# A change to a kernel

A Trainium2 kernel in Tile. Each change is traced through the code before it is run; then its result is given, and at the end why.

## The inputs

From the reference program:

~~~python
D_MODEL = 1024
BATCH = 1
SEQ = 256
DEPTH = 1
GRID_W = 64
DA_HEADS = 4
DA_HEAD_DIM = 64
DA_V_DIM = 2 * DA_HEAD_DIM
DA_WIDTH = DA_HEADS * DA_V_DIM
Q_BLOCK = 128
ROPE_THETA = 10000.0
NA_HEADS = 8
NA_HEAD_DIM = 64
NA_WIDTH = NA_HEADS * NA_HEAD_DIM
NA_KH_MAX = 8
NA_KW = 16
N_BRANCHES = 2
IN_COLS = 3 * DA_WIDTH + 3 * NA_WIDTH + N_BRANCHES * D_MODEL
IN_SPLITS = (DA_WIDTH, 2 * DA_WIDTH, 3 * DA_WIDTH,
             3 * DA_WIDTH + NA_WIDTH, 3 * DA_WIDTH + 2 * NA_WIDTH,
             3 * DA_WIDTH + 3 * NA_WIDTH)
N_EXPERTS = 32
TOP_K = 4
D_EXPERT = 1024
SWIGLU_ALPHA = 1.702
SWIGLU_LIMIT = 7.0
MOE_BLOCK = 256
LN_EPS = 1e-5
RMS_EPS = 1e-5
DEEPNORM_ALPHA = (2 * DEPTH) ** 0.25
DEEPNORM_BETA = (8 * DEPTH) ** -0.25
kernel_name = "hybrid_diffattn_natten_moe_deepnorm"
_drawn_inputs = setup_inputs
def setup_inputs(seed: int = 0) -> dict:
    key = jax.random.key(seed)
    ks = jax.random.split(key, 24)
    L = DEPTH
    f32 = jnp.float32
    def nrm(k, shape, s):
        return jax.random.normal(k, shape, f32) * s
    col_scale = jnp.concatenate([
        jnp.ones((2 * DA_WIDTH,), f32), jnp.full((DA_WIDTH,), DEEPNORM_BETA, f32),
        jnp.ones((2 * NA_WIDTH,), f32), jnp.full((NA_WIDTH,), DEEPNORM_BETA, f32),
        jnp.ones((N_BRANCHES * D_MODEL,), f32)])
    return {
        "x": nrm(ks[0], (BATCH, SEQ, D_MODEL), 1.0),
        "w_in": nrm(ks[1], (L, D_MODEL, IN_COLS), D_MODEL ** -0.5) * col_scale,
        "b_in": nrm(ks[2], (L, IN_COLS), 0.02),
        "lambda_q1": nrm(ks[3], (L, DA_HEAD_DIM), 0.1),
        "lambda_k1": nrm(ks[4], (L, DA_HEAD_DIM), 0.1),
        "lambda_q2": nrm(ks[5], (L, DA_HEAD_DIM), 0.1),
        "lambda_k2": nrm(ks[6], (L, DA_HEAD_DIM), 0.1),
        "subln_g": 1.0 + nrm(ks[7], (L, DA_V_DIM), 0.02),
        "rpb": nrm(ks[8], (L, NA_HEADS, 2 * NA_KH_MAX - 1, 2 * NA_KW - 1), 0.02),
        "w_branch_da": nrm(ks[9], (L, DA_WIDTH, D_MODEL), DA_WIDTH ** -0.5),
        "w_branch_na": nrm(ks[10], (L, NA_WIDTH, D_MODEL), NA_WIDTH ** -0.5),
        "w_out": nrm(ks[11], (L, D_MODEL, D_MODEL), D_MODEL ** -0.5) * DEEPNORM_BETA,
        "ln1_g": 1.0 + nrm(ks[12], (L, D_MODEL), 0.02),
        "ln1_b": nrm(ks[13], (L, D_MODEL), 0.02),
        "w_router": nrm(ks[14], (L, D_MODEL, N_EXPERTS), D_MODEL ** -0.5),
        "b_router": nrm(ks[15], (L, N_EXPERTS), 0.01),
        "w_mlp1": nrm(ks[16], (L, N_EXPERTS, D_MODEL, 2 * D_EXPERT), D_MODEL ** -0.5),
        "b_mlp1": nrm(ks[17], (L, N_EXPERTS, 2 * D_EXPERT), 0.02),
        "w_mlp2": nrm(ks[18], (L, N_EXPERTS, D_EXPERT, D_MODEL), D_EXPERT ** -0.5) * DEEPNORM_BETA,
        "b_mlp2": nrm(ks[19], (L, N_EXPERTS, D_MODEL), 0.02),
        "ln2_g": 1.0 + nrm(ks[20], (L, D_MODEL), 0.02),
        "ln2_b": nrm(ks[21], (L, D_MODEL), 0.02),
    }
def setup_inputs(seed=0):
    import zlib
    import numpy as np
    out = dict(_drawn_inputs(seed))
    spreads = {}
    factors = {'lambda_q1': 4.462,
     'lambda_k1': 3.372,
     'lambda_q2': 47.733,
     'subln_g': 4.156,
     'rpb': 48.772,
     'b_router': 3.014,
     'b_mlp1': 8.0,
     'b_mlp2': 6.504,
     'ln2_g': 8.718,
     'ln2_b': 8.107}
    for name, (base, spread) in spreads.items():
        noise = np.random.default_rng([zlib.crc32(name.encode()), seed]).standard_normal(out[name].shape)
        drawn = base * np.exp(spread * noise) if base else spread * noise
        out[name] = __import__('jax').numpy.asarray(drawn.astype(out[name].dtype))
    for name, factor in factors.items():
        out[name] = (out[name] * factor).astype(out[name].dtype)
    return out
~~~

## The kernel

This version passes the check below.

~~~python
import math
from contextlib import ExitStack
import concourse.bass as bass
import concourse.tile as tile
from concourse import mybir
from concourse._compat import with_exitstack
from concourse.masks import make_identity
F32 = mybir.dt.float32
F32R = mybir.dt.float32r
I32 = mybir.dt.int32
AF = mybir.ActivationFunctionType
ALU = mybir.AluOpType
AX = mybir.AxisListType
T = 256
D = 1024
NE = 32
CAP = 64
RING = 11
SPL = 4
AHEAD = (4, 7)
ALPHA = 2.0 ** 0.25
LN_EPS = 1e-5
LAM_INIT = 0.8 - 0.6 * math.exp(-0.3 * 0)
LIMIT = 7.0
SIG = 1.702
NEG = -1.0e30
@with_exitstack
def block_kernel(ctx: ExitStack, tc: tile.TileContext, x, xT, w_in, cols_in, b_v, lam_v,
                 rpbx, w_da, w_na, w_out, ln1_g, ln1_b, w_router, b_router,
                 w1, b1, w2, b2, ln2_g, ln2_b, consts, out):
    nc = tc.nc
    keep = ctx.enter_context(tc.tile_pool(name="keep", bufs=1))
    ringp = ctx.enter_context(tc.tile_pool(name="ring", bufs=RING))
    splp = ctx.enter_context(tc.tile_pool(name="spl", bufs=SPL))
    big = ctx.enter_context(tc.tile_pool(name="big", bufs=1))
    pp = ctx.enter_context(tc.tile_pool(name="pp", bufs=1, space=bass.MemoryType.PSUM))
    def act(o, i, f=AF.Copy, **kw):
        return nc.scalar.activation(o, i, f, **kw)
    def tt(o, a, b, op):
        return nc.vector.tensor_tensor(out=o, in0=a, in1=b, op=op)
    def bc(src, parts=128):
        n = src.shape[-1]
        return bass.AP(tensor=src.tensor, offset=src.offset, ap=[[0, parts], [1, n]])
    chunks = []
    for g in range(10):
        for s in range(2):
            chunks.append((w_in[s * 512:(s + 1) * 512, g * 512:(g + 1) * 512]
                           .rearrange("(k p) c -> p k c", p=128), 4))
    for half in range(2):
        for w in (w_da, w_na):
            chunks.append((w[:, half * 512:(half + 1) * 512].rearrange("(k p) c -> p k c", p=128), 4))
    for s in range(4):
        chunks.append((w_out[s * 256:(s + 1) * 256, :].rearrange("(k p) c -> p k c", p=128), 2))
    N1 = len(chunks)
    def m1c(e, c):
        return w1[e, c * 128:(c + 1) * 128, :].rearrange("(k p) c -> p k c", p=128), 1
    def m2c(e, c):
        return w2[e, c * 256:(c + 1) * 256, :].rearrange("(p k) c -> p k c", p=128), 2
    seq = []
    for e in range(NE + 1):
        if e < NE:
            seq += [("m1", e, c) for c in range(8)]
        if e:
            seq += [("m2", e - 1, c) for c in range(4)]
    for kind, e, c in seq:
        chunks.append((m1c if kind == "m1" else m2c)(e, c))
    NCH = len(chunks)
    ring = {}
    EXTRA = tuple(N1 + j for j in AHEAD)
    queue = [i for i in range(NCH) if i not in EXTRA]
    home = {}
    def spl_tile():
        return splp.tile([128, 2048], F32, name="ring2", tag="sp")
    def an_tile():
        return big.tile([128, 2048], F32, name="ring3", tag="an")
    def ring_tile():
        return ringp.tile([128, 2048], F32, name="ring")
    def feed(where=ring_tile, i=None, eng=nc.sync):
        if i is None:
            if not queue:
                return
            i = queue.pop(0)
        src, k = chunks[i]
        t = where()
        v = t.rearrange("p (k c) -> p k c", k=k)
        if i == 0:
            for j in range(4):
                eng.dma_start(v[:, j], src[:, j])
                load_x(j)
        elif i < 3:
            for j in range(2):
                eng.dma_start(v[:, 2 * j:2 * j + 2], src[:, 2 * j:2 * j + 2])
        else:
            eng.dma_start(v, src)
        ring[i] = t
        home[i] = where
    def refill(i):
        if i not in EXTRA:
            feed(home[i])
    parts = {}
    def split_tile():
        t = splp.tile([128, 2, 1024], F32R, name="sp", tag="sp")
        return t[:, 0], t[:, 1]
    def split(i):
        if i < N1 and (i, 0) not in parts:
            for u in range(2):
                s = ring[i][:, u * 1024:(u + 1) * 1024]
                ws = split_tile()
                act(ws[0], s)
                tt(ws[1], s, ws[0].bitcast(F32), ALU.subtract)
                k = chunks[i][1] // 2
                parts[i, u] = [w.rearrange("p (k c) -> p k c", k=k) for w in ws]
    def wsplit(i):
        k = chunks[i][1] // 2
        p = [parts.pop((i, u)) for u in range(2)]
        return [lambda r, cols=slice(None), n=n: p[r // k][n][:, r % k, cols] for n in range(2)]
    ident = keep.tile([128, 128], F32, name="ident")
    lstrict = keep.tile([128, 128], F32, name="lstrict")
    ones = keep.tile([128, 128], F32, name="ones")
    eps = keep.tile([128, 1], F32, name="eps")
    warm = keep.tile([128, 1], F32, name="warm")
    maskM = keep.tile([128, 2, NE], F32, name="maskM")
    gates = keep.tile([128, 2, NE], F32, name="gates")
    posm = keep.tile([128, 2, NE], F32, name="posm")
    most = keep.tile([1, 1], I32, name="most")
    wr = keep.tile([128, 8, NE], F32, name="wr")
    br = keep.tile([NE, 2], F32, name="br")
    make_identity(nc, ident)
    nc.vector.memset(ones, 1.0)
    nc.vector.memset(eps, LN_EPS)
    act(warm, eps, AF.Exp)
    nc.gpsimd.affine_select(out=lstrict, in_=ones, compare_op=ALU.is_gt, fill=0.0, base=0,
                            pattern=[[1, 128]], channel_multiplier=-1)
    def preload(f, after):
        act(warm[0:1], after, f, scale=0.0, bias=eps[0:1])
    after = {}
    def at(key, f, *a):
        after.setdefault(key, []).append((f, a))
    def run_after(key):
        for f, a in after.pop(key, ()):
            f(*a)
    p1_scope = ctx.enter_context(ExitStack())
    p1 = p1_scope.enter_context(tc.tile_pool(name="p1", bufs=1))
    xTt = big.tile([128, 8, T], F32, name="xTt", tag="an")
    col = keep.tile([128, 57], F32, name="col")
    binT, gcol, g1col, b1col = col[:, 0:40], col[:, 40:41], col[:, 41:49], col[:, 49:57]
    cst = p1.tile([128, 2 * T + 64], F32, name="cst")
    cs = cst[:, 0:2 * T].rearrange("p (a t) -> p a t", a=2)
    msk = cst[:, 2 * T:]
    lamt = p1.tile([128, 4, 64], F32, name="lamt")
    def load_x(q):
        nc.sync.dma_start(xTt[:, 2 * q:2 * q + 2],
                          xT[256 * q:256 * q + 256, :].rearrange("(k p) t -> p k t", p=128))
    p = pp.tile([128, 512], F32, name="tp", bufs=1)
    for j in range(10):
        nc.tensor.matmul(p[:, 0:128], lhsT=ones, rhs=ones, start=True, stop=True)
    bv = [p1.tile([128, 1, 512], F32, name="bv", tag="nb", bufs=3) for j in range(2)]
    for i in range(RING):
        feed()
        if i == 2:
            nc.sync.dma_start(col, cols_in)
            nc.sync.dma_start(cst, consts)
        if i == 4:
            nc.sync.dma_start(lamt.rearrange("p a b -> p (a b)"), bc(lam_v))
            for j in range(2):
                nc.sync.dma_start(bv[j][:, 0], bc(b_v[j]))
    XH = big.tile([128, 8, T], F32R, name="XH", tag="xh")
    XL = big.tile([128, 8, T], F32R, name="XL", tag="xl")
    w0 = [[w.rearrange("p (k c) -> p k c", k=2) for w in split_tile()] for u in range(2)]
    for j in range(4):
        u, r = divmod(j, 2)
        v = ring[0][:, j * 512:(j + 1) * 512]
        parts[0, u] = w0[u]
        act(w0[u][0][:, r], v)
        tt(w0[u][1][:, r], v, w0[u][0][:, r].bitcast(F32), ALU.subtract)
        s = slice(2 * j, 2 * j + 2)
        act(XH[:, s], xTt[:, s])
        tt(XL[:, s], xTt[:, s], XH[:, s].bitcast(F32), ALU.subtract)
    nlam = p1.tile([128, 1], F32, name="nlam")
    lt = p1.tile([128, 2, 64], F32, name="lt")
    ls = p1.tile([128, 2], F32, name="ls")
    def neg_lam():
        tt(lt[:, 0], lamt[:, 0], lamt[:, 1], ALU.mult)
        tt(lt[:, 1], lamt[:, 2], lamt[:, 3], ALU.mult)
        nc.vector.tensor_reduce(out=ls, in_=lt, axis=AX.X, op=ALU.add)
        act(ls, ls, AF.Exp)
        tt(nlam, ls[:, 1:2], ls[:, 0:1], ALU.subtract)
        nc.vector.tensor_scalar(nlam, nlam, -LAM_INIT, None, op0=ALU.add)
        nc.vector.tensor_scalar(gcol, gcol, 1.0 - LAM_INIT, None, op0=ALU.mult)
    qk_da = big.tile([128, 8, T], F32, name="qk_da", tag="qkd")
    qk_na = big.tile([128, 8, T], F32, name="qk_na", tag="qkn")
    vt = [big.tile([128, 2, 512], F32, name=f"v{j}") for j in range(2)]
    pj = {}
    def proj_t(i):
        g, s = divmod(i, 2)
        wh, wl = wsplit(i)
        if s == 0:
            pj[g] = pp.tile([128, 4, T], F32, name="pj", bufs=2)
        for k in range(4):
            kk = s * 4 + k
            for c in range(4):
                cc = slice(c * 128, (c + 1) * 128)
                for j, (a, b) in enumerate(((wh, XH), (wl, XH), (wh, XL))):
                    nc.tensor.matmul(pj[g][:, c], lhsT=a(k, cc), rhs=b[:, kk],
                                     start=(kk == 0 and j == 0 and c % 2 == 0),
                                     stop=(kk == 7 and j == 2), skip_group_check=True)
    def proj_v(i):
        g, s = divmod(i, 2)
        wh, wl = wsplit(i)
        if s == 0:
            pj[g] = pp.tile([128, 2, 512], F32, name="pj", bufs=2)
        for k in range(4):
            kk = s * 4 + k
            for h in range(2):
                hh = slice(h * 128, (h + 1) * 128)
                for j, (a, b) in enumerate(((XH, wh), (XH, wl), (XL, wh))):
                    nc.tensor.matmul(pj[g][:, h], lhsT=a[:, kk, hh], rhs=b(k),
                                     start=(kk == 0 and j == 0), stop=(kk == 7 and j == 2),
                                     skip_group_check=True)
    def evac_t(g, dst, f=AF.Identity):
        for c in range(4):
            act(dst[:, c], pj[g][:, c], f, bias=binT[:, 4 * g + c:4 * g + c + 1])
    def rope(dst, g):
        cb = cs[:, 0:1].to_broadcast([128, 2, T])
        for u in range(2):
            qb = p1.tile([128, 2, T], F32, name="qb", tag="pr", bufs=2)
            for c in range(2):
                act(qb[:, c], pj[g][:, 2 * u + c], AF.Identity,
                    bias=binT[:, 4 * g + 2 * u + c:4 * g + 2 * u + c + 1])
            tm = p1.tile([128, 2, T], F32, name="tm", tag="w", bufs=2)
            for r in range(4):
                a, b = 32 * r, 32 * (r ^ 1)
                tt(tm[b:b + 32], qb[a:a + 32], cs[a:a + 32, 1:2].to_broadcast([32, 2, T]), ALU.mult)
            d = dst[:, 2 * u:2 * u + 2]
            tt(d, qb, cb, ALU.mult)
            tt(d, d, tm, ALU.add)
    def evac_v(g, j):
        tt(vt[j], pj[g], bv[j].to_broadcast([128, 2, 512]), ALU.add)
    SC, W, WT = {}, {}, {}
    aTsq = big.tile([128, 2, 4, T], F32, name="aTsq", tag="nh")
    aT, sq = aTsq[:, 0], aTsq[:, 1]
    PV = {}
    def da_scores(h):
        for c in range(2):
            SC[h, c] = pp.tile([128, 2, T], F32, name="sc", bufs=2)
        for q in range(2):
            for c in range(2):
                cc = slice(c * 64, (c + 1) * 64)
                nc.tensor.matmul(SC[h, c][:, q], lhsT=qk_da[cc, h, q * 128:(q + 1) * 128],
                                 rhs=qk_da[cc, 4 + h, :], start=True, stop=True)
    def da_softmax(h):
        pr = {}
        sms = {}
        for c in range(2):
            sc = SC.pop((h, c))
            sm = sms[c] = p1.tile([128, 4, 2], F32, name="sm", bufs=4)
            nc.vector.tensor_reduce(out=sm[:, 0], in_=sc, axis=AX.X, op=ALU.max)
            nc.vector.tensor_scalar(sm[:, 1], sm[:, 0], -0.125, None, op0=ALU.mult)
            pr[c] = p1.tile([128, 2, T], F32, name="pr", bufs=2)
            for q in range(2):
                act(pr[c][:, q], sc[:, q], AF.Exp, bias=sm[:, 1, q:q + 1], scale=0.125,
                    accum_out=sm[:, 2, q:q + 1])
            nc.vector.reciprocal(out=sm[:, 3], in_=sm[:, 2])
        W[h] = p1.tile([128, 2, T], F32, name="w", bufs=2)
        for q in range(2):
            nc.vector.tensor_scalar(pr[1][:, q], pr[1][:, q], sms[1][:, 3, q:q + 1], nlam,
                                    op0=ALU.mult, op1=ALU.mult)
            nc.vector.scalar_tensor_tensor(out=W[h][:, q], in0=pr[0][:, q], scalar=sms[0][:, 3, q:q + 1],
                                           in1=pr[1][:, q], op0=ALU.mult, op1=ALU.add)
    def w_transpose(key):
        w = W.pop(key)
        tp = pp.tile([128, 2, T], F32, name="tp", bufs=1)
        for q in range(2):
            for k in range(2):
                nc.tensor.transpose(tp[:, k, q * 128:(q + 1) * 128], w[:, q, k * 128:(k + 1) * 128], ident)
        WT[key] = p1.tile([128, 2, T], F32, name="wt", bufs=2)
        act(WT[key], tp)
    def da_pv(h):
        wt = WT.pop(h)
        pv = pp.tile([128, T], F32, name="pv", bufs=1)
        for k in range(2):
            nc.tensor.matmul(pv, lhsT=vt[0][:, k, h * 128:(h + 1) * 128], rhs=wt[:, k],
                             start=(k == 0), stop=(k == 1))
        act(aT[:, h], pv)
        act(sq[:, h], aT[:, h], AF.Square)
    AA = big.tile([128, 2, 4, T], F32R, name="AA", tag="an")
    AH, AL = AA[:, 0], AA[:, 1]
    def da_norm(u):
        hh = slice(2 * u, 2 * u + 2)
        ms = pp.tile([128, 2, T], F32, name="tp", bufs=1)
        nc.tensor.matmul(ms, lhsT=ones, rhs=sq[:, hh], start=True, stop=True)
        rs = p1.tile([128, 2, T], F32, name="tm", tag="w", bufs=2)
        act(rs, ms, AF.Sqrt, scale=1.0 / 128.0, bias=eps)
        nc.vector.reciprocal(out=rs, in_=rs)
        nc.vector.scalar_tensor_tensor(out=rs, in0=aT[:, hh], scalar=gcol, in1=rs,
                                       op0=ALU.mult, op1=ALU.mult)
        act(AH[:, hh], rs)
        tt(AL[:, hh], rs, AH[:, hh].bitcast(F32), ALU.subtract)
    NB = {}
    def na_bias(h):
        NB[h] = p1.tile([128, 2, T], F32, name="nb", bufs=3)
        nc.sync.dma_start(NB[h], rpbx[h].rearrange("(q p) k -> p q k", p=128))
        v = NB[h].rearrange("p q (r c) -> p (q r) c", c=64)
        nc.gpsimd.tensor_tensor(out=v, in0=v, in1=msk[:, None, :].to_broadcast([128, 8, 64]), op=ALU.add)
    def na_scores(h):
        rr = slice((h % 2) * 64, (h % 2) * 64 + 64)
        SC["n", h] = pp.tile([128, 2, T], F32, name="sc", bufs=2)
        for q in range(2):
            nc.tensor.matmul(SC["n", h][:, q], lhsT=qk_na[rr, h // 2, q * 128:(q + 1) * 128],
                             rhs=qk_na[rr, 4 + h // 2, :], start=True, stop=True)
    def na_softmax(h):
        sc = SC.pop(("n", h))
        nb = NB.pop(h)
        s = p1.tile([128, 2, T], F32, name="pr", bufs=2)
        nc.vector.scalar_tensor_tensor(out=s, in0=sc, scalar=0.125, in1=nb, op0=ALU.mult, op1=ALU.add)
        sm = p1.tile([128, 4, 2], F32, name="sm", bufs=4)
        nc.vector.tensor_reduce(out=sm[:, 0], in_=s, axis=AX.X, op=ALU.max)
        nc.vector.tensor_scalar(sm[:, 1], sm[:, 0], -1.0, None, op0=ALU.mult)
        w = p1.tile([128, 2, T], F32, name="w", bufs=2)
        W["n", h] = w
        for q in range(2):
            act(w[:, q], s[:, q], AF.Exp, bias=sm[:, 1, q:q + 1], accum_out=sm[:, 2, q:q + 1])
        nc.vector.reciprocal(out=sm[:, 3], in_=sm[:, 2])
        for q in range(2):
            nc.vector.tensor_scalar(w[:, q], w[:, q], sm[:, 3, q:q + 1], None, op0=ALU.mult)
    NN = []
    def na_alloc():
        n = big.tile([128, 2, 4, T], F32R, name="NN", tag="nh")
        NN.extend((n[:, 0], n[:, 1]))
    def na_pv(h):
        wt = WT.pop(("n", h))
        r = (h % 2) * 64
        if h % 2 == 0:
            PV["n"] = pp.tile([128, T], F32, name="pv", bufs=1)
        pv = PV["n"]
        for k in range(2):
            nc.tensor.matmul(pv[r:r + 64], lhsT=vt[1][:, k, h * 64:(h + 1) * 64], rhs=wt[:, k],
                             start=(k == 0), stop=(k == 1), skip_group_check=True)
        if h % 2 == 1:
            act(NN[0][:, h // 2], pv)
            tt(NN[1][:, h // 2], pv, NN[0][:, h // 2].bitcast(F32), ALU.subtract)
    G = {}
    YB = {}
    MT = {}
    def gate_alloc(n):
        G[n] = big.tile([128, 8, T], F32, name="gate" + n, tag={"a": "qkd", "b": "qkn"}[n])
    def gate(n, g, half, f):
        evac_t(g, G[n][:, 4 * half:4 * half + 4], f)
    def branch(i):
        half, n = divmod(i - 20, 2)
        wh, wl = wsplit(i)
        h_, l_ = ((AH, AL), NN)[n]
        y = pp.tile([128, 4, T], F32, name="pj", bufs=2)
        YB[half, n] = y
        for c in range(4):
            cc = slice(c * 128, (c + 1) * 128)
            for k in range(4):
                for j, (a, b) in enumerate(((wh, h_), (wl, h_), (wh, l_))):
                    nc.tensor.matmul(y[:, c], lhsT=a(k, cc), rhs=b[:, k],
                                     start=(k == 0 and j == 0 and c % 2 == 0),
                                     stop=(k == 3 and j == 2), skip_group_check=True)
    def gate_a(half):
        y = YB[half, 0]
        for u in range(2):
            g = slice(4 * half + 2 * u, 4 * half + 2 * u + 2)
            tt(G["a"][:, g], G["a"][:, g], y[:, 2 * u:2 * u + 2], ALU.mult)
    def merge(half):
        y = YB[half, 1]
        if half == 0:
            MT["h"] = big.tile([128, 8, T], F32R, name="MH", tag="xh")
            MT["l"] = big.tile([128, 8, T], F32R, name="ML", tag="xl")
        gb = G["b"]
        for u in range(2):
            g = slice(4 * half + 2 * u, 4 * half + 2 * u + 2)
            tt(gb[:, g], gb[:, g], y[:, 2 * u:2 * u + 2], ALU.mult)
            tt(gb[:, g], gb[:, g], G["a"][:, g], ALU.add)
            act(MT["h"][:, g], gb[:, g])
            tt(MT["l"][:, g], gb[:, g], MT["h"][:, g].bitcast(F32), ALU.subtract)
    OUT = {}
    def outproj(steps):
        ws = {s: wsplit(24 + s) for s in steps}
        if 0 in steps:
            for t in range(2):
                for h in range(2):
                    nm = ("sc", "sc", "tp", "pv")[2 * t + h]
                    OUT[t, h] = pp.tile([128, 512], F32, name=nm, bufs=2 if nm == "sc" else 1)
        for t in range(2):
            tk = slice(t * 128, (t + 1) * 128)
            for h in range(2):
                hs = slice(h * 512, (h + 1) * 512)
                for s in steps:
                    wh, wl = ws[s]
                    for k in range(2):
                        kk = 2 * s + k
                        for j, (a, b) in enumerate(((MT["h"], wh), (MT["h"], wl), (MT["l"], wh))):
                            nc.tensor.matmul(OUT[t, h], lhsT=a[:, kk, tk], rhs=b(k, hs),
                                             start=(kk == 0 and j == 0), stop=(kk == 7 and j == 2),
                                             skip_group_check=True)
    late = {}
    def late_loads():
        late["x"] = big.tile([128, 2, D], F32, name="xres", tag="an")
        nc.sync.dma_start(late["x"], x.rearrange("(q p) d -> p q d", p=128))
        for nm, src in (("g", ln1_g), ("b", ln1_b)):
            late[nm] = big.tile([128, D], F32, name="ln" + nm, tag="v" + str(int(nm == "b")))
            nc.sync.dma_start(late[nm], bc(src))
    def router_loads():
        nc.sync.dma_start(wr, w_router.rearrange("(k p) e -> p k e", p=128))
        nc.sync.dma_start(br[:, 0:1], b_router.rearrange("(e o) -> e o", o=1))
    def router_fold():
        p = pp.tile([128, 512], F32, name="tp", bufs=1)
        for k in range(8):
            nc.tensor.matmul(p[:NE, 0:1], lhsT=wr[:, k], rhs=b1col[:, k:k + 1], start=(k == 0), stop=(k == 7))
        tt(br[:, 1:2], br[:, 0:1], p[:NE, 0:1], ALU.add)
        tt(wr, wr, g1col.rearrange("p (k o) -> p k o", o=1).to_broadcast([128, 8, NE]), ALU.mult)
    at(2, rope, qk_da[:, 0:4], 0)
    at(5, neg_lam)
    at(4, rope, qk_da[:, 4:8], 1)
    at(6, evac_v, 2, 0)
    for h in range(4):
        at(6 + h, da_scores, h)
        at(6 + h, da_softmax, h)
        at(7 + h, w_transpose, h)
        at(8 + h, da_pv, h)
    at(8, evac_t, 3, qk_na[:, 0:4])
    at(10, evac_t, 4, qk_na[:, 4:8])
    at(12, evac_v, 5, 1)
    at(12, da_norm, 0)
    at(12, da_norm, 1)
    at(12, na_alloc)
    for h, i in enumerate((11, 12, 13, 14, 14, 15, 16, 16)):
        at(i - 2, na_bias, h)
        at(i, na_scores, h)
        at(i, na_softmax, h)
        at(i + 1, w_transpose, ("n", h))
        at(i + 2, na_pv, h)
    at(13, gate_alloc, "a")
    at(14, gate, "a", 6, 0, AF.Identity)
    at(16, gate, "a", 7, 1, AF.Identity)
    at(17, gate_alloc, "b")
    at(18, lambda: act(G["a"], G["a"], AF.Sigmoid))
    at(18, gate, "b", 8, 0, AF.Sigmoid)
    at(20, gate, "b", 9, 1, AF.Sigmoid)
    at(21, gate_a, 0)
    at(21, merge, 0)
    at(23, gate_a, 1)
    at(23, merge, 1)
    at(20, router_loads)
    at(22, router_fold)
    at(23, late_loads)
    at(23, lambda: preload(AF.Sqrt, G["b"][0:1, 7, 0:1]))
    for i in range(N1):
        if i + 1 < N1:
            split(i + 1)
        if i < 20:
            (proj_v if i // 2 in (2, 5) else proj_t)(i)
        elif i < 24:
            branch(i)
        elif i < 26:
            outproj((i - 24,))
        elif i == 27:
            outproj((2, 3))
        refill(i)
        if i == N1 - 1:
            for j in range(SPL):
                feed(spl_tile)
        run_after(i)
        if i == 18:
            p1_scope.close()
            p2 = ctx.enter_context(tc.tile_pool(name="p2", bufs=1))
            extra_scope = ctx.enter_context(ExitStack())
            extra = extra_scope.enter_context(tc.tile_pool(name="extra", bufs=len(EXTRA)))
            for j in EXTRA:
                feed(lambda: extra.tile([128, 2048], F32, name="extra"), j, nc.gpsimd)
    slot = p2.tile([128, CAP], F32, name="slot")
    slotp = p2.tile([128, 1], F32, name="slotp")
    stack = p2.tile([128, NE], F32R, name="stack")
    for j in range(2):
        nc.gpsimd.iota(slotp[j * CAP:(j + 1) * CAP], pattern=[[0, 1]], base=1, channel_multiplier=1,
                       allow_small_or_imprecise_dtypes=True)
    for j in range(3):
        nc.vector.tensor_copy(stack[j * NE:(j + 1) * NE], ident[:NE, :NE])
    alid = p2.tile([128, 128], F32, name="alid")
    nc.gpsimd.iota(slot, pattern=[[1, CAP]], base=1, channel_multiplier=0,
                   allow_small_or_imprecise_dtypes=True)
    nc.gpsimd.tensor_scalar(alid, ident, ALPHA, None, op0=ALU.mult)
    order = ctx.enter_context(ExitStack())
    order.enter_context(tc.manual_schedule())
    xs1 = [big.tile([128, 2, D], F32R, name=f"x1{j}", tag=("qkd", "qkn")[j]) for j in range(2)]
    x1 = big.tile([128, 2, D], F32, name="x1", tag="nh")
    xn = late["x"]
    st = [keep.tile([128, 2, 6], F32, name="bnst", bufs=2) for t in range(2)]
    mv = [keep.tile([128, 4], F32, name="bnmv", bufs=2) for t in range(2)]
    def cut(h):
        return slice(h * 512, (h + 1) * 512)
    def residual(t, h):
        v = x1[:, t, cut(h)]
        nc.vector.scalar_tensor_tensor(out=v, in0=xn[:, t, cut(h)], scalar=ALPHA, in1=OUT[t, h],
                                       op0=ALU.mult, op1=ALU.add)
        nc.vector.bn_stats(out=st[t][:, h, :], in_=v)
    def normal(t):
        m = mv[t]
        nc.vector.bn_aggr(out=m[:, 0:2], in_=st[t])
        act(m[:, 2:3], m[:, 1:2], AF.Sqrt, bias=eps)
        nc.vector.reciprocal(out=m[:, 3:4], in_=m[:, 2:3])
        for h in range(2):
            nc.vector.tensor_scalar(xn[:, t, cut(h)], x1[:, t, cut(h)], m[:, 0:1], m[:, 3:4],
                                    op0=ALU.subtract, op1=ALU.mult)
    def affine(t, h, eng=nc.vector):
        v = x1[:, t, cut(h)]
        eng.tensor_tensor(out=v, in0=xn[:, t, cut(h)], in1=late["g"][:, cut(h)], op=ALU.mult)
        eng.tensor_tensor(out=v, in0=v, in1=late["b"][:, cut(h)], op=ALU.add)
    x1T = big.tile([128, 8, T], F32, name="x1T", tag="xh")
    lgs = {}
    def x1_high(t, h):
        act(xs1[0][:, t, cut(h)], x1[:, t, cut(h)])
    def x1_low(t, h):
        tt(xs1[1][:, t, cut(h)], x1[:, t, cut(h)], xs1[0][:, t, cut(h)].bitcast(F32), ALU.subtract)
    def turn(t):
        pt = [pp.tile([128, 4, 128], F32, name="sc", bufs=2) for u in range(2)]
        for u in range(2):
            for k in range(4):
                nc.tensor.transpose(pt[u][:, k], xn[:, t, (4 * u + k) * 128:(4 * u + k + 1) * 128], ident)
            act(x1T[:, 4 * u:4 * u + 4, t * 128:(t + 1) * 128], pt[u])
    def logits(t):
        pl = pp.tile([128, 512], F32, name="tp", bufs=1)
        for k in range(8):
            nc.tensor.matmul(pl[:NE, 0:128], lhsT=wr[:, k], rhs=x1T[:, k, t * 128:(t + 1) * 128],
                             start=(k == 0), stop=(k == 7))
        lt_ = keep.tile([NE, 128], F32, name="lgT", bufs=1)
        act(lt_, pl[:NE, 0:128], AF.Identity, bias=br[:, 1:2])
        lgs[t] = lt_
    def logits_rows(t):
        p = pp.tile([128, 512], F32, name="pv", bufs=1)
        nc.tensor.transpose(p[:, 0:NE], lgs[t], ident[:NE, :NE])
        lgs[t] = p
    def choose(t):
        pl = lgs[t][:, 0:NE]
        m8 = keep.tile([128, 8], F32, name="m8", bufs=2)
        nc.vector.max(out=m8, in_=pl)
        nm = keep.tile([128, 2], F32, name="nm", bufs=2)
        lr = keep.tile([128, NE], F32, name="lr", bufs=2)
        top = keep.tile([128, 8], F32, name="top", bufs=2)
        nc.vector.memset(top[:, 4:8], -3.0e38)
        nc.vector.tensor_copy(top[:, 0:4], m8[:, 0:4])
        nc.vector.match_replace(out=lr, in_to_replace=top, in_values=pl, imm_value=-3.4e38)
        tt(maskM[:, t], lr, pl, ALU.not_equal)
        lg = keep.tile([128, NE], F32, name="lg", bufs=2)
        nc.vector.tensor_copy(lg, pl)
        nc.vector.tensor_scalar(nm[:, 0:1], m8[:, 0:1], -1.0, None, op0=ALU.mult)
        lgs[t] = lg, nm
    PC = {}
    def count(t):
        PC[t] = pp.tile([128, 512], F32, name="sc", bufs=2)
        if t == 1:
            nc.tensor.matmul(PC[t][:, 0:NE], lhsT=ones, rhs=maskM[:, 0], start=True, stop=False)
        nc.tensor.matmul(PC[t][:, 0:NE], lhsT=lstrict, rhs=maskM[:, t], start=(t == 0), stop=True)
    def place(t):
        nc.vector.scalar_tensor_tensor(out=posm[:, t], in0=PC[t][:, 0:NE], scalar=1.0, in1=maskM[:, t],
                                       op0=ALU.add, op1=ALU.mult)
    def softmax_gates():
        for t in range(2):
            lg, nm = lgs[t]
            ex = keep.tile([128, NE], F32, name="ex", bufs=2)
            act(ex, lg, AF.Exp, bias=nm[:, 0:1])
            nc.vector.scalar_tensor_tensor(out=ex, in0=ex, scalar=1.0, in1=maskM[:, t], op0=ALU.mult,
                                           op1=ALU.mult, accum_out=nm[:, 1:2])
            nc.vector.reciprocal(out=nm[:, 1:2], in_=nm[:, 1:2])
            nc.vector.tensor_scalar(gates[:, t], ex, nm[:, 1:2], None, op0=ALU.mult)
            if t == 1:
                preload(AF.Sigmoid, ex[0:1, 0:1])
        pn = pp.tile([128, 512], F32, name="pv", bufs=1)
        for t in range(2):
            nc.tensor.matmul(pn[0:1, 0:NE], lhsT=ones[:, 0:1], rhs=maskM[:, t], start=(t == 0), stop=(t == 1))
        cmax = keep.tile([1, 1], F32, name="cmax")
        nc.vector.tensor_reduce(out=cmax, in_=pn[0:1, 0:NE], axis=AX.X, op=ALU.max)
        nc.vector.tensor_copy(most, cmax)
    P, XS, HP, HS, OP, AS, GT, GS = {}, {}, {}, {}, {}, {}, {}, {}
    def gather_alloc(g):
        P[g] = p2.tile([128, 2, 4, CAP], F32R, name="P", bufs=2)
        XS[g] = big.tile([128, 8, 4, CAP], F32, name="XS", tag=("xh", "xl")[g % 2])
    def pick(g, ts=slice(0, 2)):
        v = posm[:, ts, 4 * g:4 * g + 4].rearrange("p t (e o) -> p t e o", o=1)
        n = slot.rearrange("p (o u c) -> p o u c", o=1, u=1)
        shape = [128, v.shape[1], 4, CAP]
        return tt(P[g][:, ts], n.to_broadcast(shape), v.to_broadcast(shape), ALU.is_equal)
    def gather_mm(g, k):
        px = pp.tile([128, 4, CAP], F32, name="pv" if k % 2 else "tp", bufs=1)
        for j in range(2):
            for t in range(2):
                nc.tensor.matmul(px, lhsT=xs1[j][:, t, k * 128:(k + 1) * 128], rhs=P[g][:, t],
                                 start=(j + t == 0), stop=(j + t == 2))
        act(XS[g][:, k], px)
    rows = p2.tile([128, 512], F32R, name="rows")
    def token_rows():
        z = p2.tile([128, 2, 3, NE], F32, name="z")
        hi = z[:, :, 0].bitcast(F32R)
        nc.vector.tensor_copy(hi, gates)
        tt(z[:, :, 1], gates, z[:, :, 0], ALU.subtract)
        nc.vector.tensor_copy(z[:, :, 2], posm)
        nc.vector.memset(rows[0:64, 256:512].bitcast(F32), 0.0)
        nc.vector.memset(rows[64:96, 0:256].bitcast(F32), 0.0)
        return z
    def token_rows_turn(z):
        p = pp.tile([128, 2, 128], F32, name="pv", bufs=1)
        for t in range(2):
            nc.tensor.transpose(p[0:96, t], z[:, t].rearrange("p a e -> p (a e)"), ident)
        v = p.rearrange("p t n -> p (t n)")
        act(rows[0:64, 0:256], v[0:64])
        act(rows[64:96, 256:512], v[64:96])
    def onehot(e):
        p = pp.tile([128, 512], F32, name="pv", bufs=1)
        nc.tensor.matmul(p, lhsT=stack[0:96, e:e + 1].to_broadcast([96, 128]), rhs=rows[0:96], start=True, stop=True)
        GT[e] = p2b.tile([128, 256], F32R, name="GT", bufs=2)
        nc.vector.tensor_scalar(GT[e], p[:, 256:512], slotp[:, 0:1], None, op0=ALU.is_equal)
        GS[e] = keep.tile([128, 1], F32, name="GS", bufs=3)
        w = p2b.tile([128, 4 * CAP], F32, name="as", bufs=2)
        nc.vector.scalar_tensor_tensor(out=w, in0=GT[e].bitcast(F32), scalar=1.0, in1=p[:, 0:256], op0=ALU.mult,
                                       op1=ALU.mult, accum_out=GS[e])
    bT = []
    def bias_load():
        bT.append(big.tile([NE, 2048], F32, name="b1r", tag="xl"))
        nc.gpsimd.dma_start(bT[0], b1)
    def bias_turn():
        v = bT.pop().rearrange("e (h j p k s) -> e h s k j p", h=2, j=2, k=2, s=2)
        p = pp.tile([128, 2, 2, 2, 2, NE], F32, name="tp", bufs=1)
        for h in range(2):
            for s in range(2):
                for k in range(2):
                    for j in range(2):
                        nc.tensor.transpose(p[:, h, s, k, j], v[:, h, s, k, j], ident[:NE, :NE])
        bT.append(p2.tile([128, 2, 8, NE], F32, name="bT", bufs=1))
        act(bT[0], p.rearrange("p h s k j e -> p h (s k j) e"))
    def m1(i, e, c):
        if c == 0:
            for h in range(2):
                HP[h] = pp.tile([128, 512], F32, name="sc", bufs=2)
        for h in range(2):
            for j in range(2):
                n = h * 1024 + j * 512
                ins = nc.tensor.matmul(HP[h][j * CAP:(j + 1) * CAP], lhsT=XS[e // 4][:, c, e % 4],
                                       rhs=ring[i][:, n:n + 512], start=(c == 0), stop=(c == 7),
                                       skip_group_check=True)
        refill(i)
        if c == 7:
            HS[e] = big.tile([128, 2, 512], F32, name="hs", tag=f"v{e % 2}")
            act(HS[e][:, 0], HP[0])
            nc.vector.tensor_copy(HS[e][:, 1], HP[1])
        return ins
    def activate(e):
        AS[e] = p2b.tile([128, 4, 2, CAP], F32, name="AS", bufs=2)
        w = []
        for h in range(2):
            v = HS[e][:, h].rearrange("q (p k s) -> q s k p", k=2, s=2)
            p = pp.tile([128, 2, 2, 128], F32, name="sc", bufs=2)
            for s in range(2):
                for k in range(2):
                    nc.tensor.transpose(p[:, s, k], v[:, s, k], ident)
            gl = p2b.tile([128, 2, 4 * CAP], F32, name="gl", bufs=2)
            b = bT[0][:, h, :, e:e + 1].to_broadcast([128, 8, CAP])
            tt(gl.rearrange("p s (k c) -> p (s k) c", c=CAP), p.rearrange("p s k (j c) -> p (s k j) c", c=CAP), b,
               ALU.add)
            g, l = gl[:, 0], gl[:, 1]
            s = p2b.tile([128, 4 * CAP], F32, name="as", bufs=2)
            nc.vector.tensor_scalar(g, g, LIMIT, None, op0=ALU.min)
            act(s, g, AF.Sigmoid, scale=SIG)
            nc.vector.tensor_scalar(l, l, -LIMIT, LIMIT, op0=ALU.max, op1=ALU.min)
            w.append((g, l, s))
        for h in range(2):
            g, l, s = w[h]
            nc.vector.scalar_tensor_tensor(out=g, in0=l, scalar=1.0, in1=g, op0=ALU.add, op1=ALU.mult)
            a = AS[e][:, 2 * h:2 * h + 2].rearrange("p j k c -> p k j c")
            tt(a, g.rearrange("p (k j c) -> p k j c", k=2, j=2), s.rearrange("p (k j c) -> p k j c", k=2, j=2),
               ALU.mult)
        if e == NE - 1:
            preload(AF.Sqrt, s[0:1, 0:1])
    def m2(i, e, c):
        if c == 0:
            OP[e] = pp.tile([128, 512], F32, name="tp", bufs=1)
        for k in range(2):
            for j in range(2):
                n = k * 1024 + j * 512
                nc.tensor.matmul(OP[e][j * CAP:(j + 1) * CAP], lhsT=AS[e][:, c, k], rhs=ring[i][:, n:n + 512],
                                 start=(c + k == 0), stop=(c == 3 and k == 1), skip_group_check=True)
        refill(i)
        if c == 3:
            gate_o(e)
    OHL = {}
    def gate_o(e):
        oh = p2b.tile([128, 512], F32R, name="oh", bufs=1)
        ol = p2b.tile([128, 512], F32R, name="ol", bufs=1)
        act(oh, OP[e], scale=GS[e])
        nc.vector.scalar_tensor_tensor(out=ol, in0=OP[e], scalar=GS[e], in1=oh.bitcast(F32),
                                       op0=ALU.mult, op1=ALU.subtract)
        OHL[e] = oh, ol
    def combine(e):
        for w in OHL[e]:
            for t in range(2):
                for j in range(2):
                    r = slice(j * CAP, (j + 1) * CAP)
                    nc.tensor.matmul(Y[t][:, j], lhsT=GT[e][r, t * 128:(t + 1) * 128], rhs=w[r], start=False, stop=False,
                                     skip_group_check=True)
    def y_start(t, h):
        nc.tensor.matmul(Y[t][:, h], lhsT=alid, rhs=x1[:, t, cut(h)], start=True, stop=False, skip_group_check=True)
    yb = []
    def y_bias_load():
        yb.append(big.tile([64, D], F32, name="b2t", tag="v1"))
        for j in range(2):
            nc.gpsimd.dma_start(yb[0][j * NE:(j + 1) * NE], b2)
    def y_bias(h):
        bh = p2b.tile([64, 512], F32R, name="bh", tag="oh", bufs=1)
        bl = p2b.tile([64, 512], F32R, name="bl", tag="ol", bufs=1)
        act(bh, yb[0][:, cut(h)])
        tt(bl, yb[0][:, cut(h)], bh.bitcast(F32), ALU.subtract)
        for t in range(2):
            for w in bh, bl:
                nc.tensor.matmul(Y[t][:, h], lhsT=rows[0:64, t * 128:(t + 1) * 128], rhs=w, start=False, stop=False,
                                 skip_group_check=True)
    lnt = [None]
    def load_ln2():
        lnt[0] = big.tile([128, 2, D], F32, name="ln2", tag="nh")
        for j, src in enumerate((ln2_g, ln2_b)):
            nc.gpsimd.dma_start(lnt[0][0:1, j], bc(src, 1))
    def spread_ln2(j, h):
        p = pp.tile([128, 512], F32, name="pv", bufs=1)
        nc.tensor.matmul(p, lhsT=ones[0:1], rhs=lnt[0][0:1, j, cut(h)], start=True, stop=True)
        act(lnt[0][:, j, cut(h)], p)
    def row_stats(h):
        for t in range(2):
            nc.vector.bn_stats(out=st[t][:, h, :], in_=Y[t][:, h])
    for e in range(NE):
        if e:
            at(("m1", e, 2), onehot, e)
            at(("m2", e - 1, 0), activate, e)
        at(("m1", e + 2, 1) if e + 2 < NE else ("m2", e + 1, 1) if e + 1 < NE else ("m2", e, 3), combine, e)
        g = e // 4 + 1
        if g < NE // 4:
            if e % 4 == 0:
                at(("m1", e, 1), gather_alloc, g)
                at(("m1", e, 1), pick, g)
            for k in range(2):
                at(("m1", e, 5), gather_mm, g, 2 * (e % 4) + k)
    late_z = []
    def gates_late():
        preload(AF.Exp, mv[1][0:1, 2:3])
        softmax_gates()
        late_z.append(token_rows())
    at(("m1", 0, 2), gates_late)
    at(("m1", 0, 4), lambda: token_rows_turn(late_z[0]))
    at(("m1", 0, 7), onehot, 0)
    at(("m1", 0, 7), activate, 0)
    at(("m1", 0, 7), y_bias_load)
    at(("m1", 1, 4), y_bias, 0)
    at(("m1", 1, 6), y_bias, 1)
    at(("m1", NE // 2, 0), load_ln2)
    for j in range(2):
        for h in range(2):
            at(("m1", NE // 2 + 1 + j, 3 + h), spread_ln2, j, h)
    at(("m2", NE - 1, 3), row_stats, 0)
    Y = [pp.tile([128, 2, 512], F32, name="pj", bufs=2) for t in range(2)]
    residual(0, 0)
    residual(0, 1)
    normal(0)
    residual(1, 0)
    affine(0, 0)
    affine(0, 1, nc.gpsimd)
    residual(1, 1)
    bias_load()
    turn(0)
    normal(1)
    x1_high(0, 0)
    logits(0)
    y_start(0, 0)
    affine(1, 0)
    affine(1, 1, nc.gpsimd)
    turn(1)
    logits_rows(0)
    choose(0)
    x1_high(0, 1)
    y_start(0, 1)
    x1_high(1, 0)
    logits(1)
    count(0)
    feed(an_tile)
    logits_rows(1)
    x1_low(0, 0)
    gather_alloc(0)
    place(0)
    pick(0, slice(0, 1))
    bias_turn()
    choose(1)
    count(1)
    x1_low(1, 0)
    place(1)
    pick(0, slice(1, 2))
    y_start(1, 0)
    x1_high(1, 1)
    for k in range(4):
        gather_mm(0, k)
    x1_low(0, 1)
    x1_low(1, 1)
    m1(N1, *seq[0][1:])
    y_start(1, 1)
    for k in range(4, 6):
        gather_mm(0, k)
    m1(N1 + 1, *seq[1][1:])
    for k in range(6, 8):
        gather_mm(0, k)
    for j, (kind, e, c) in enumerate(seq):
        if j > 1:
            (m1 if kind == "m1" else m2)(N1 + j, e, c)
            if N1 + j == EXTRA[-1]:
                extra_scope.close()
                p2b = ctx.enter_context(tc.tile_pool(name="p2b", bufs=1))
        run_after((kind, e, c))
    order.close()
    assert not after
    def rest(e, cols):
        for j in range(2):
            pos = p2b.tile([128, 128], F32, name="rpos", tag="as", bufs=2)
            nc.gpsimd.iota(pos, pattern=[[1, 128]], base=CAP + 1 + 128 * j, channel_multiplier=0,
                           allow_small_or_imprecise_dtypes=True)
            oh = p2b.tile([128, 2, 128], F32, name="roh", tag="gl", bufs=2)
            og = p2b.tile([128, 2, 128], F32, name="rog", tag="gl", bufs=2)
            for t in range(2):
                nc.vector.tensor_scalar(oh[:, t], pos, cols[:, 0, t, 0:1], None, op0=ALU.is_equal)
                nc.vector.tensor_scalar(og[:, t], pos, cols[:, 0, t, 0:1], cols[:, 1, t, 0:1],
                                        op0=ALU.is_equal, op1=ALU.mult)
            gt = p2b.tile([128, 2, 128], F32, name="rgt", tag="GT", bufs=2)
            p = pp.tile([128, 2, 128], F32, name="pv", bufs=1)
            for t in range(2):
                nc.tensor.transpose(p[:, t], og[:, t], ident)
            act(gt, p)
            xg = big.tile([128, 8, 128], F32, name="rxg", tag="v0")
            for u in range(2):
                p = pp.tile([128, 4, 128], F32, name="sc", bufs=2)
                for k in range(4):
                    kk = 4 * u + k
                    for n in range(4):
                        v = xs1[n // 2][:, n % 2, kk * 128:(kk + 1) * 128].bitcast(F32)
                        nc.tensor.matmul(p[:, k], lhsT=v, rhs=oh[:, n % 2], start=(n == 0), stop=(n == 3))
                act(xg[:, 4 * u:4 * u + 4], p)
            aT = big.tile([128, 8, 128], F32, name="raT", tag="v1")
            def load(src, q):
                w = []
                for u in range(2):
                    w.append(ringp.tile([128, 4, 512], F32, name="rw", tag="ring"))
                    nc.sync.dma_start(w[u], src[bass.ds(e, 1), u * 512:(u + 1) * 512, q * 512:(q + 1) * 512]
                                      .rearrange("o (k p) c -> p (o k) c", p=128))
                return w
            for q in range(4):
                w = load(w1, q)
                p = pp.tile([128, 512], F32, name="tp", bufs=1)
                for k in range(8):
                    nc.tensor.matmul(p, lhsT=xg[:, k], rhs=w[k // 4][:, k % 4], start=(k == 0), stop=(k == 7))
                hb = p2b.tile([128, 256, 2], F32, name="rh", tag="oh", bufs=1)
                src = b1[bass.ds(e, 1), q * 512:(q + 1) * 512]
                nc.sync.dma_start(hb.rearrange("p a b -> p (a b)"), src.to_broadcast([128, 512]))
                tt(hb, hb, p.rearrange("p (a b) -> p a b", b=2), ALU.add)
                g = p2b.tile([128, 2, 256], F32, name="rg", tag="ol", bufs=1)
                nc.vector.tensor_scalar(g[:, 0], hb[:, :, 0], LIMIT, None, op0=ALU.min)
                nc.vector.tensor_scalar(hb[:, :, 1], hb[:, :, 1], -LIMIT, LIMIT, op0=ALU.max, op1=ALU.min)
                act(g[:, 1], g[:, 0], AF.Sigmoid, scale=SIG)
                nc.vector.scalar_tensor_tensor(out=g[:, 0], in0=hb[:, :, 1], scalar=1.0, in1=g[:, 0],
                                               op0=ALU.add, op1=ALU.mult)
                tt(g[:, 0], g[:, 0], g[:, 1], ALU.mult)
                p = pp.tile([128, 2, 128], F32, name="pv", bufs=1)
                for u in range(2):
                    nc.tensor.transpose(p[:, u], g[:, 0, u * 128:(u + 1) * 128], ident)
                act(aT[:, 2 * q:2 * q + 2], p)
            for h in range(2):
                w = load(w2, h)
                p = pp.tile([128, 512], F32, name="tp", bufs=1)
                for k in range(8):
                    nc.tensor.matmul(p, lhsT=aT[:, k], rhs=w[k // 4][:, k % 4], start=(k == 0), stop=(k == 7))
                o = p2b.tile([128, 512], F32, name="ro", tag="oh", bufs=1)
                act(o, p)
                for t in range(2):
                    nc.tensor.matmul(Y[t][:, h], lhsT=gt[:, t], rhs=o, start=False, stop=False, skip_group_check=True)
    n_most = nc.values_load(most[0:1, 0:1], min_val=0, max_val=T)
    with tc.If(n_most > CAP):
        cols = p2.tile([128, 2, 2, NE + 1], F32, name="rcols", tag="P", bufs=2)
        nxt = p2.tile([128, 2, 2, NE + 1], F32, name="rnext", tag="P", bufs=2)
        nc.vector.memset(cols, 0.0)
        nc.vector.memset(nxt, 0.0)
        nc.vector.tensor_copy(cols[:, 0, :, 0:NE], posm)
        nc.vector.tensor_copy(cols[:, 1, :, 0:NE], gates)
        with tc.For_i(0, NE, 1) as er:
            rest(er, cols)
            nc.vector.tensor_copy(nxt[:, :, :, 0:NE], cols[:, :, :, 1:NE + 1])
            nc.vector.tensor_copy(cols, nxt)
        row_stats(0)
    fin = big.tile([128, 2, D], F32, name="fin", tag="qkd")
    row_stats(1)
    for t in range(2):
        m = mv[t]
        nc.vector.bn_aggr(out=m[:, 0:2], in_=st[t])
        act(m[:, 2:3], m[:, 1:2], AF.Sqrt, bias=eps)
        nc.vector.reciprocal(out=m[:, 3:4], in_=m[:, 2:3])
    nmr = keep.tile([128, 1], F32, name="nmr")
    nc.vector.scalar_tensor_tensor(out=nmr, in0=mv[1][:, 0:1], scalar=-1.0, in1=mv[1][:, 3:4],
                                   op0=ALU.mult, op1=ALU.mult)
    for t, h in ((1, 1), (0, 0), (0, 1), (1, 0)):
        v, y, m = fin[:, t, cut(h)], Y[t][:, h], mv[t]
        g, b = [lnt[0][:, j, cut(h)] for j in range(2)]
        if (t, h) == (1, 1):
            act(v, y, AF.Identity, scale=m[:, 3:4], bias=nmr)
            nc.gpsimd.tensor_tensor(out=v, in0=v, in1=g, op=ALU.mult)
            nc.gpsimd.tensor_tensor(out=v, in0=v, in1=b, op=ALU.add)
        else:
            nc.vector.scalar_tensor_tensor(out=v, in0=y, scalar=m[:, 0:1], in1=g, op0=ALU.subtract, op1=ALU.mult)
            nc.vector.scalar_tensor_tensor(out=v, in0=v, scalar=m[:, 3:4], in1=b, op0=ALU.mult, op1=ALU.add)
        (nc.sync, nc.scalar)[h].dma_start(out[t * 128:(t + 1) * 128, cut(h)], v)
def layouts(inp):
    import numpy as np
    a = {k: np.asarray(v) for k, v in inp.items()}
    f = np.float32
    r = {}
    r["x"] = a["x"][0]
    r["xT"] = np.ascontiguousarray(a["x"][0].T)
    r["w_in"] = a["w_in"][0]
    b = a["b_in"][0]
    r["cols_in"] = np.concatenate([b.reshape(40, 128), a["subln_g"], a["ln1_g"].reshape(8, 128),
                                  a["ln1_b"].reshape(8, 128)]).T
    r["b_v"] = np.stack([b[1024:1536], b[2560:3072]])
    r["lam_v"] = np.concatenate([a[k][0] for k in ("lambda_q1", "lambda_k1", "lambda_q2", "lambda_k2")])
    q = np.arange(T)
    row = q[None, :] // 64 - q[:, None] // 64 + 7
    col = np.clip(q[None, :] % 64 - q[:, None] % 64 + 15, 0, 30)
    r["rpbx"] = np.ascontiguousarray(a["rpb"][0][:, row, col])
    r["w_da"] = a["w_branch_da"][0]
    r["w_na"] = a["w_branch_na"][0]
    r["w_out"] = a["w_out"][0]
    r["ln1_g"], r["ln1_b"] = a["ln1_g"][0], a["ln1_b"][0]
    r["w_router"], r["b_router"] = a["w_router"][0], a["b_router"][0]
    r["w1"], r["b1"] = a["w_mlp1"][0], a["b_mlp1"][0]
    r["w2"], r["b2"] = a["w_mlp2"][0], a["b_mlp2"][0]
    r["ln2_g"], r["ln2_b"] = a["ln2_g"][0], a["ln2_b"][0]
    inv = f(10000.0) ** (-np.arange(0, 64, 2, dtype=f) / f(64))
    ang = (np.arange(T, dtype=f)[:, None] * inv[None, :].astype(f)).astype(f)
    ang = np.concatenate([ang, ang], 1).T
    cos, sin = np.cos(ang.astype(np.float64)), np.sin(ang.astype(np.float64))
    sin[32:] *= -1.0
    c = np.arange(64)
    s0 = np.clip(c - 8, 0, 48)[:, None]
    m = np.where((c[None, :] >= s0) & (c[None, :] < s0 + 16), 0.0, NEG)
    r["consts"] = np.concatenate([np.concatenate([v, v]) for v in (cos, sin, m)], 1).astype(f)
    return r
def kernel(**inputs):
    import numpy as np
    import concourse.bacc as bacc
    from concourse.bass_utils import run_bass_kernel_spmd
    nc = bacc.Bacc("TRN2", target_bir_lowering=False, num_devices=1)
    arrays, args = {}, []
    for name, v in layouts(inputs).items():
        v = np.ascontiguousarray(v)
        arrays[f"in_{name}_dram"] = v
        args.append(nc.dram_tensor(f"in_{name}_dram", v.shape, mybir.dt.from_np(v.dtype),
                                   kind="ExternalInput").ap())
    o = nc.dram_tensor("out_0_dram", (T, D), F32, kind="ExternalOutput").ap()
    with tile.TileContext(nc) as tc:
        block_kernel(tc, *args, o)
    r = run_bass_kernel_spmd(nc, [arrays], core_ids=[0])
    return r.results[0]["out_0_dram"].reshape(1, T, D)
~~~

## The check

Each version is built for the chip and then run in the instruction-level simulator with its race detector on. The run must end, and the outputs must be finite and agree with the reference within bounds. A version can fail by a data race, a semaphore race, a deadlock, NaN or inf, wrong values, a read of memory that it has not written, or a refusal by the build. The simulator fills memory that was never written with NaN and refuses most reads of bytes that still belong to an earlier tile. Tile gives a tile its slot at its first write; tiles of one tag take their slots in the order in which the code first writes them, while other ready work may be reordered; a deadlock over slots is found when the kernel is built. The race detector takes semaphore waits and drains, with what follows from them, as order. Queue order serves between TensorE's matmuls and transposes, except in the row-tile case below; on another engine it does not order a compute instruction's write after an earlier compute instruction's read, whatever the distance. It also counts as data races, when nothing orders them, two engines on one PSUM bank and 32-partition quadrant, reads included; two matmuls from different row tiles of one tiling mode into one bank and quadrant; and two Pool instructions in which different Q7 cores both read or both write the same 16 partitions, the cores being counted from each operand's start partition. A wait on an engine's compute instruction covers its earlier compute instructions. Most reads of SBUF or PSUM bytes last written under another tensor's name are refused, padding included.

## Change 1, to the kernel above

~~~diff
--- before.py
+++ after.py
@@ -302,12 +302,14 @@
         nc.sync.dma_start(NB[h], rpbx[h].rearrange("(q p) k -> p q k", p=128))
         v = NB[h].rearrange("p q (r c) -> p (q r) c", c=64)
         nc.gpsimd.tensor_tensor(out=v, in0=v, in1=msk[:, None, :].to_broadcast([128, 8, 64]), op=ALU.add)
-    def na_scores(h):
-        rr = slice((h % 2) * 64, (h % 2) * 64 + 64)
-        SC["n", h] = pp.tile([128, 2, T], F32, name="sc", bufs=2)
+    def na_scores(p):
+        for s in range(2):
+            SC["n", 2 * p + s] = pp.tile([128, 2, T], F32, name="sc", bufs=2)
         for q in range(2):
-            nc.tensor.matmul(SC["n", h][:, q], lhsT=qk_na[rr, h // 2, q * 128:(q + 1) * 128],
-                             rhs=qk_na[rr, 4 + h // 2, :], start=True, stop=True)
+            for s in range(2):
+                rr = slice(s * 64, s * 64 + 64)
+                nc.tensor.matmul(SC["n", 2 * p + s][:, q], lhsT=qk_na[rr, p, q * 128:(q + 1) * 128],
+                                 rhs=qk_na[rr, 4 + p, :], start=True, stop=True)
     def na_softmax(h):
         sc = SC.pop(("n", h))
         nb = NB.pop(h)
@@ -327,18 +329,16 @@
     def na_alloc():
         n = big.tile([128, 2, 4, T], F32R, name="NN", tag="nh")
         NN.extend((n[:, 0], n[:, 1]))
-    def na_pv(h):
-        wt = WT.pop(("n", h))
-        r = (h % 2) * 64
-        if h % 2 == 0:
-            PV["n"] = pp.tile([128, T], F32, name="pv", bufs=1)
-        pv = PV["n"]
+    def na_pv(p):
+        wt = [WT.pop(("n", 2 * p + s)) for s in range(2)]
+        pv = pp.tile([128, T], F32, name="pv", bufs=1)
         for k in range(2):
-            nc.tensor.matmul(pv[r:r + 64], lhsT=vt[1][:, k, h * 64:(h + 1) * 64], rhs=wt[:, k],
-                             start=(k == 0), stop=(k == 1), skip_group_check=True)
-        if h % 2 == 1:
-            act(NN[0][:, h // 2], pv)
-            tt(NN[1][:, h // 2], pv, NN[0][:, h // 2].bitcast(F32), ALU.subtract)
+            for s in range(2):
+                h = 2 * p + s
+                nc.tensor.matmul(pv[s * 64:s * 64 + 64], lhsT=vt[1][:, k, h * 64:(h + 1) * 64], rhs=wt[s][:, k],
+                                 start=(k == 0), stop=(k == 1), skip_group_check=True)
+        act(NN[0][:, p], pv)
+        tt(NN[1][:, p], pv, NN[0][:, p].bitcast(F32), ALU.subtract)
     G = {}
     YB = {}
     MT = {}
@@ -427,12 +427,14 @@
     at(12, da_norm, 0)
     at(12, da_norm, 1)
     at(12, na_alloc)
-    for h, i in enumerate((11, 12, 13, 14, 14, 15, 16, 16)):
-        at(i - 2, na_bias, h)
-        at(i, na_scores, h)
-        at(i, na_softmax, h)
-        at(i + 1, w_transpose, ("n", h))
-        at(i + 2, na_pv, h)
+    for p, i in enumerate((11, 13, 14, 16)):
+        for h in (2 * p, 2 * p + 1):
+            at(i - 2, na_bias, h)
+        at(i, na_scores, p)
+        for h in (2 * p, 2 * p + 1):
+            at(i, na_softmax, h)
+            at(i + 1, w_transpose, ("n", h))
+        at(i + 2, na_pv, p)
     at(13, gate_alloc, "a")
     at(14, gate, "a", 6, 0, AF.Identity)
     at(16, gate, "a", 7, 1, AF.Identity)
~~~

### Trace

**Step 1. The diff, hunk by hunk.**
- `na_scores(p)`: takes a pair of heads, creates two tiles of PSUM tag `sc` (bufs=2), and interleaves row halves 0:64 and 64:128 for q = 0, 1.
- `na_pv(p)`: pops two `wt` tiles, creates one `pv` tile (bufs=1), and writes partitions 0:64 and 64:128 alternately for k = 0, 1. The two evacuating instructions follow in the same call.
- Schedule loop: pairs at i = 11, 13, 14, 16. Biases run at i-2, scores and both softmaxes at i, both transposes at i+1, and `na_pv` at i+2. Tags touched: `nb` (3), `pr` (2), `w` (2), `wt` (2), `sm` (4), and PSUM `sc`, `tp` (1), `pv` (1).

**Step 2. `na_scores`, banks and row tiles.** Each `sc` tile is [128, 2, 256] F32, which is 2048 bytes per partition, one bank. With p=0, s=0 writes `SC["n", 0]` and s=1 writes `SC["n", 1]`. Do two row tiles meet in one bank? The PSUM page of the Trainium skill makes that a collision in one bank and quadrant. Here s selects both the row half and the tile, so each bank sees one row tile at q=0 and at q=1. `rr` is 0:64 or 64:128 on both operands, so operand partitions match. For p=3 the indices are `qk_na[rr, 3, ...]` and `qk_na[rr, 7, :]`, inside 8. The next pair gets the slots only after the softmax reads release them. No conflict arises here.

**Step 3. `na_pv`, interleaved accumulation.** The order is k=0 s=0 (start), k=0 s=1 (start), k=1 s=0, k=1 s=1. Could the second start clear the first group's bits? The Trainium skill's PSUM page limits the clear to the bank times the written quadrants. s=0 writes quadrants 0-1 and s=1 writes quadrants 2-3, so the groups are independent. The contraction uses all 128 rows, so these are column tiles rather than row tiles. `act(NN[0][:, p], pv)` reads all 128 partitions after all four matmuls. `NN` indices are p = 0..3, as h // 2 was.

**Step 4. `nb`, three slots.** First writes run bv0, bv1 (prologue), NB0, NB1 (9), NB2, NB3 (11), NB4, NB5 (12), NB6, NB7 (14). NB0 takes the third slot, and NB1 takes bv0's, whose last read is `evac_v(2, 0)` at 6. In step 11 the p=0 softmaxes are registered ahead of the p=1 biases, so NB2 and NB3 have the slots of NB0 and NB1. NB4 takes bv1's after `at(12, evac_v, 5, 1)`. NB5 needs NB2's slot, which `na_softmax(2)` frees at 13, later in the code. Is that a cycle? `na_softmax(2)` needs NB2, its scores, and `pr`, `sm`, `w` slots, none of which comes from NB5. The `nb` tag by itself only delays the load.

**Step 5. `w`, two slots.** Holders of the tag: `W[h] = p1.tile([128, 2, T], F32, name="w", bufs=2)` in `da_softmax`, `w = p1.tile(... name="w", bufs=2)` in `na_softmax`, and the `tag="w", bufs=2` tiles `tm` in `rope` and `rs` in `da_norm`. By hand:
- Step 9: `da_softmax(3)` writes W3; step 10: `w_transpose(3)` frees it.
- Step 11: `na_softmax(0)` writes W n0, then `na_softmax(1)` writes W n1. Both slots are now held.
- Both are read last by `w_transpose(("n", 0))` and `w_transpose(("n", 1))`, registered at i+1 = 12.
- Step 12 runs in registration order: `evac_v(5, 1)`, `da_norm(0)`, `da_norm(1)`, `na_alloc`, and only then the p=0 transposes, because the `at(12, da_norm, ...)` lines precede the loop.

So `rs` of `da_norm(0)` is the third tile of tag `w`, and it needs W n0 or W n1 released. Before the change only W n0 was written at 11; W n1 came at 12 after both `da_norm` calls, so one slot stayed free for `rs`.

**Step 6. Can the transposes run ahead of `da_norm`?** That reordering would resolve the shortage, since they are otherwise ready. `w_transpose` begins with `tp = pp.tile([128, 2, T], F32, name="tp", bufs=1)`, and `da_norm` with `ms = pp.tile([128, 2, T], F32, name="tp", bufs=1)`. The two share a tag with one slot. First writes of one tag follow code order, so `tp` goes W3's transpose, ms0, ms1, n0, n1.

ms0 is released only after its reader `act(rs, ms, AF.Sqrt, ...)`. That instruction is also the first write of `rs`, which needs a `w` slot. The chain is:
- `act(rs, ms, ...)` of `da_norm(0)` waits for W n0 or W n1 to be released;
- that release waits for `w_transpose(("n", 0))` or `(("n", 1))`;
- those transposes wait for the single `tp` slot, which is ms0's and then ms1's;
- ms0 waits for `act(rs, ms, ...)`.

The cycle closes.

**Step 7. Is there an escape?** Could `rs` be written before W n1, leaving n1 to wait? W n1's first write, the Exp in `na_softmax(1)` at 11, stands earlier in the code than `rs` at 12, and order within a tag is fixed. Could W n0 be released without its transpose? `w = W.pop(key)` in `w_transpose` is its only consumer after the final scaling in `na_softmax`. Could W n1 never get its slot? Then `rs`, behind it in the tag, would be stuck as well. No schedule that keeps both tag orders gets through.

**Step 8. Remaining places.** `pr` (2): each `s` is freed by the Exp of its own softmax, so it turns over. `sm` (4) is likewise short-lived. `wt` (2): n0 and n1 at 12 are freed by `na_pv(0)` at 13; n2 and n3 at 14 by `na_pv(1)` at 15, ahead of the p=2 transposes there in registration order. At 18 `na_pv(3)` still runs before `p1_scope.close()`. No new tile enlarges a pool.

**Step 9. Weighing.** The PSUM rewrites of steps 2 and 3 hold. The fault is the slot cycle between tag `w` (n0, n1, rs) and tag `tp` (ms0, n0), which follows from code order alone and so is independent of timing. It is met during scheduling, before any data could race or go wrong. The forecast is a deadlock over slots, found when the kernel is built.

Verdict before the run: it deadlocks (chance of passing: 4 in 100).

### Result

The version deadlocked.

~~~text
DeadlockException: Deadlock detected!
Tile lnb_1947 (needed by I-1948, InstDMACopy from kernel.py::405) is waiting for a slot of tag 'v1' of pool 'big' (bufs=1); all of that tag's slots are held by v1_171.
Tile tp_1066 (needed by I-1067, InstMatmult from kernel.py::291) is waiting for a slot of tag 'tp' (without tag= or offset=, a tile's tag is its name) of pool 'pp' (bufs=1); all of that tag's slots are held by tp_1058.
Tile tm_1060 (needed by I-1061, InstActivation from kernel.py::38) is waiting for a slot of tag 'w' of pool 'p1' (bufs=2); all of that tag's slots are held by w_977, w_988.
Tile nb_1289 (needed by I-1290, InstDMACopy from kernel.py::302) is waiting for a slot of tag 'nb' (without tag= or offset=, a tile's tag is its name) of pool 'p1' (bufs=3); all of that tag's slots are held by nb_1089, nb_1092, nb_1286.
Tile pr_1264 (needed by I-1265, InstTensorScalarPtr from kernel.py::317) is waiting for a slot of tag 'pr' (without tag= or offset=, a tile's tag is its name) of pool 'p1' (bufs=2); all of that tag's slots are held by pr_1164, pr_1175.
Tile sc_1437 (needed by I-1439, InstMatmult from kernel.py::311) is waiting for a slot of tag 'sc' (without tag= or offset=, a tile's tag is its name) of pool 'pp' (bufs=2); all of that tag's slots are held by sc_1258, sc_1259.
Tile gateb_1539 (needed by I-1605, InstActivation from kernel.py::38) is waiting for a slot of tag 'qkn' of pool 'big' (bufs=1); all of that tag's slots are held by qk_na_169.
Tile sp_1739 (needed by I-1740, InstActivation from kernel.py::38) is waiting for a slot of tag 'sp' (without tag= or offset=, a tile's tag is its name) of pool 'spl' (bufs=4); all of that tag's slots are held by sp_1620, sp_1623, sp_1676, sp_1679.
[cut]
~~~

## Trying a fix

Steps 5 and 6 found it: `tm_1060` (`rs` of `da_norm(0)`) waits on `w_977` and `w_988` (n0, n1), while `tp_1066` (ms1) waits on `tp_1058` (ms0). A repair must place both `da_norm` calls before n0 and n1 take tag `w`; the message is cut.

~~~diff
--- before.py
+++ after.py
@@ -425,6 +425,6 @@
     at(10, evac_t, 4, qk_na[:, 4:8])
     at(12, evac_v, 5, 1)
-    at(12, da_norm, 0)
-    at(12, da_norm, 1)
+    at(11, da_norm, 0)
+    at(11, da_norm, 1)
     at(12, na_alloc)
     for p, i in enumerate((11, 13, 14, 16)):
~~~

At 11 the calls stand after `da_pv(3)`, which completes `sq`, and before `na_softmax(0)`. `W[2]` and `W[3]` are transposed by 10, so both `rs` tiles find slots and return them without the neighbourhood heads. Tag `tp` becomes W3, ms0, ms1, n0, n1, tag `w` rs0, rs1, n0, n1, both acyclic. Later pairs transpose before the next softmax; `wt` and `nb` turn over. No space is added. A hidden race remains the small risk. Chance of passing: 92 in 100.

The patched version passed the check.

The pass confirms that writing both `rs` tiles ahead of n0 and n1 cures the fault for the check; the patched version was not run on a chip. "A repair must place both `da_norm` calls before n0 and n1 take tag `w`" is too strong: by the code order, registering them at 12 behind the pair's transposes would break this cycle as well, though that was not run. The change stays whole; pair 0's softmax outputs give up their place in tag `w` ahead of the norm.

## Why change 1 failed

The rule that decides the case is stated with the check: tiles of one tag are first written in the order in which the code writes them, and a deadlock over slots is found when the kernel is built. Before the change, head 1's softmax was registered behind both `da_norm` calls, so one `w` slot stayed free for `rs` while head 0 held the other.

On a chip. The build stops while the instructions are being ordered, so no program exists and nothing reaches a chip.

The trace in hindsight. Steps 5 to 7 decided it. The result settles the question in step 6 whether the transposes could run ahead: they could not. The `nb` doubt of step 4 closes too: by position the holders `nb_1089` and `nb_1092` are likely NB4 and NB5, so NB5 got its slot; the tile that waits, `nb_1289`, is likely NB7, as a consequence of the cycle. The interleaved matmuls of steps 2 and 3 stand unchanged in the patched version, which passed.

To carry over. When a change adds or moves first writes of a tag, list every user of that tag, those under other names included, in the order of their first writes, and check that the release of a held slot does not need, directly or through other tags, a slot that is queued behind the tile waiting for it.
